# A change to a kernel

A Trainium2 kernel in Tile. Each change is traced through the code before it is run; then its result is given, and at the end why.

## The inputs

From the reference program:

~~~python
D_MODEL = 1024
BATCH = 1
SEQ = 2048
DEPTH = 2
CHUNK = 64
MIX_WIDTH = D_MODEL
ATT_HEADS = 8
ATT_HEAD_DIM = 64
ATT_WIDTH = ATT_HEADS * ATT_HEAD_DIM
LEFT_CHUNKS = 8
BAND = (LEFT_CHUNKS + 1) * CHUNK
REL_CLIP = 256
RET_HEADS = 4
RET_HEAD_DIM = 128
RET_WIDTH = RET_HEADS * RET_HEAD_DIM
SPLIT_WIDTHS = (ATT_WIDTH, ATT_WIDTH, ATT_WIDTH, ATT_WIDTH,
                RET_WIDTH, RET_WIDTH, RET_WIDTH, RET_WIDTH)
IN_WIDTH = sum(SPLIT_WIDTHS)
EPS = 1e-6
ROPE_BASE = 10000.0
NEG_INF = -1e30
kernel_name = "hybrid_chunked_attn_retention"
_drawn_inputs = setup_inputs
def setup_inputs(seed: int = 0) -> dict:
    key = jax.random.key(seed)
    kx, kg, ki, ko, kb, kf = jax.random.split(key, 6)
    x = jax.random.normal(kx, (BATCH, SEQ, D_MODEL), jnp.float32)
    positions = jnp.arange(SEQ, dtype=jnp.int32)
    norm_gain = 1.0 + 0.02 * jax.random.normal(kg, (DEPTH, D_MODEL), jnp.float32)
    w_in = jax.random.normal(ki, (DEPTH, D_MODEL, IN_WIDTH), jnp.float32) * D_MODEL ** -0.5
    w_out = jax.random.normal(ko, (DEPTH, MIX_WIDTH, D_MODEL), jnp.float32) * MIX_WIDTH ** -0.5
    rel_bias = 0.1 * jax.random.normal(kb, (DEPTH, ATT_HEADS, 2 * REL_CLIP + 1), jnp.float32)
    final_gain = 1.0 + 0.02 * jax.random.normal(kf, (D_MODEL,), jnp.float32)
    return {"x": x, "positions": positions, "norm_gain": norm_gain, "w_in": w_in,
            "w_out": w_out, "rel_bias": rel_bias, "final_gain": final_gain}
def setup_inputs(seed=0):
    import zlib
    import numpy as np
    out = dict(_drawn_inputs(seed))
    spreads = {}
    factors = {'rel_bias': 8.0, 'final_gain': 2.703}
    for name, (base, spread) in spreads.items():
        noise = np.random.default_rng([zlib.crc32(name.encode()), seed]).standard_normal(out[name].shape)
        drawn = base * np.exp(spread * noise) if base else spread * noise
        out[name] = __import__('jax').numpy.asarray(drawn.astype(out[name].dtype))
    for name, factor in factors.items():
        out[name] = (out[name] * factor).astype(out[name].dtype)
    return out
~~~

## The kernel

This version passes the check below.

~~~python
from contextlib import ExitStack
import concourse.bass as bass
import concourse.tile as tile
from concourse import mybir
from concourse.masks import make_identity
from concourse._compat import with_exitstack
F16 = mybir.dt.float16
BF16 = mybir.dt.bfloat16
F32 = mybir.dt.float32
I32 = mybir.dt.int32
AF = mybir.ActivationFunctionType
ALU = mybir.AluOpType
AX = mybir.AxisListType
PSUM = bass.MemoryType.PSUM
DRAM = bass.MemoryType.DRAM
P = 128
EPS = 1e-6
SQRT_HALF_PI = 1.5707963267948966
RELW = 767
NEG = -1e20
@with_exitstack
def hybrid_trunk(ctx: ExitStack, tc: tile.TileContext, x, pos, gain, w_in, w_out, rel, fgain,
                 invf, dmask, dcol, out):
    nc = tc.nc
    SEQ, D = x.shape
    DEPTH = w_in.shape[0]
    KT = D // P
    NT = SEQ // P
    NS = SEQ // 512
    NSW = 4
    act, dve, pool, pe, sp = nc.scalar, nc.vector, nc.gpsimd, nc.tensor, nc.sync
    E = mybir.EngineType
    cp = ctx.enter_context(tc.tile_pool(name="cp", bufs=1))
    b1 = ctx.enter_context(tc.tile_pool(name="b1", bufs=1))
    b2 = ctx.enter_context(tc.tile_pool(name="b2", bufs=2))
    b3 = ctx.enter_context(tc.tile_pool(name="b3", bufs=3))
    hp = ctx.enter_context(tc.tile_pool(name="hp", bufs=NS))
    w4 = ctx.enter_context(tc.tile_pool(name="w4", bufs=5))
    gp = ctx.enter_context(tc.tile_pool(name="gp", bufs=5))
    dp = ctx.enter_context(tc.tile_pool(name="dp", bufs=1, space=DRAM))
    psD = ctx.enter_context(tc.tile_pool(name="psD", bufs=2, space=PSUM))
    psS = ctx.enter_context(tc.tile_pool(name="psS", bufs=1, space=PSUM))
    psR = ctx.enter_context(tc.tile_pool(name="psR", bufs=2, space=PSUM))
    ctx.enter_context(tc.manual_schedule(engines={E.PE, E.DVE, E.Activation, E.Pool}))
    warm = cp.tile([P, 1], F32, tag="warm", name="warm")
    pool.memset(warm, 0.0)
    act.activation(warm, warm, AF.Exp)
    ones = cp.tile([P, P], BF16, tag="ones", name="ones")
    pool.memset(ones, 1.0)
    ident = cp.tile([P, P], F32, tag="ident", name="ident")
    make_identity(nc, ident)
    mhalf = cp.tile([P, 1], F32, tag="mhalf", name="mhalf")
    pool.memset(mhalf, -0.5)
    gsb = cp.tile([P, DEPTH * KT], F32, tag="gsb", name="gsb")
    invf_sb = cp.tile([P, 1], F32, tag="invf", name="invf_sb")
    msk = cp.tile([P, 4, P], F32, tag="msk", name="msk")
    dcs = cp.tile([P, 12], F32, tag="dcs", name="dcs")
    y_d = [dp.tile([P, D], F32, tag=f"y_d{t}", name=f"y_d{t}") for t in range(NT)]
    x_d = [dp.tile([P, D], F32, tag=f"x_d{t}", name=f"x_d{t}") for t in range(NT)]
    tab_d = [dp.tile([2, P, 512], F32, tag=f"tab{n}", name=f"tab{n}") for n in range(NS)]
    TWO_PI = 6.283185307179586
    P1 = TWO_PI * 4096.0
    PA, PB, PC, PD = 25600.0, 134.0, 1.921875, 84.0 / 16384.0
    PE_ = P1 - PA - PB - PC - PD
    QA = 6.28125
    QB = round((TWO_PI - QA) * 2.0 ** 21) / 2.0 ** 21
    QC = TWO_PI - QA - QB
    MAGIC = 12582912.0
    PI_CL = 3.14159250259399414
    def tables(n):
        T = n
        pi = b1.tile([P, 256], I32, tag="raw", name=f"pi{n}")
        for hf in range(2):
            o = n * 512 + hf * 256
            sp.dma_start(pi[hf * 64:(hf + 1) * 64, :], pos[None, o:o + 256].to_broadcast([64, 256]))
        wk = w4.tile([P, 4, 256], F32, tag="w4", name=f"rtw{T}")
        ang, k, r, k2 = (wk[:, i, :] for i in range(4))
        dve.tensor_copy(ang, pi)
        dve.tensor_scalar(ang, ang, invf_sb[:, 0:1], None, op0=ALU.mult)
        def rnd(dst, src, mul):
            dve.tensor_scalar(dst, src, mul, MAGIC, op0=ALU.mult, op1=ALU.add)
            dve.tensor_scalar(dst, dst, -MAGIC, None, op0=ALU.add)
        def sub(dst, kk, c):
            dve.scalar_tensor_tensor(out=dst, in0=kk, scalar=-c, in1=dst, op0=ALU.mult, op1=ALU.add)
        rnd(k, ang, 1.0 / P1)
        for c in (PA, PB, PC):
            sub(ang, k, c)
        yield
        dve.scalar_tensor_tensor(out=r, in0=k, scalar=-(PD + PE_), in1=ang, op0=ALU.mult, op1=ALU.add)
        rnd(k2, r, 1.0 / TWO_PI)
        sub(ang, k2, QA)
        sub(ang, k, PD)
        sub(ang, k2, QB)
        sub(ang, k, PE_)
        sub(ang, k2, QC)
        yield
        dve.tensor_scalar(ang, ang, PI_CL, -PI_CL, op0=ALU.min, op1=ALU.max)
        dve.tensor_scalar(k, ang, SQRT_HALF_PI, -TWO_PI, op0=ALU.is_gt, op1=ALU.mult)
        dve.scalar_tensor_tensor(out=k, in0=ang, scalar=SQRT_HALF_PI, in1=k, op0=ALU.add, op1=ALU.add)
        dve.tensor_scalar(k, k, PI_CL, -PI_CL, op0=ALU.min, op1=ALU.max)
        act.activation(r, ang, AF.Sin)
        act.activation(k2, k, AF.Sin)
        dve.tensor_scalar(ang, r, -1.0, None, op0=ALU.mult)
        yield
        for hf in range(2):
            sl = slice(hf * 64, hf * 64 + 64)
            cs = slice(hf * 256, hf * 256 + 256)
            sp.dma_start(tab_d[n][0, 0:64, cs], k2[sl, :])
            sp.dma_start(tab_d[n][0, 64:128, cs], k2[sl, :])
            sp.dma_start(tab_d[n][1, 0:64, cs], ang[sl, :])
            sp.dma_start(tab_d[n][1, 64:128, cs], r[sl, :])
        tab_done[0] = True
        yield
    def pow2_scale(mx, lo, nm):
        e = b2.tile([P, 1], I32, tag="p2e", name=f"e{nm}")
        s = b2.tile([P, 1], I32, tag="p2s", name=f"s{nm}", bufs=8)
        i = b2.tile([P, 1], I32, tag="p2i", name=f"i{nm}", bufs=24)
        if lo is not None:
            dve.tensor_scalar(mx, mx, lo, None, op0=ALU.max)
        dve.tensor_scalar(e, mx.bitcast(I32), 0x7F800000, None, op0=ALU.bitwise_and)
        dve.tensor_scalar(i, e, float(14 << 23), None, op0=ALU.subtract)
        dve.tensor_scalar(s, e, -1.0, float(268 << 23), op0=ALU.mult, op1=ALU.add)
        return s.bitcast(F32), i.bitcast(F32)
    def mul_cols(tag, a, b, c, nm, bufs=4):
        t_ = b2.tile([P, 1], F32, tag=tag, name=f"{tag}{nm}", bufs=bufs)
        if b is None:
            pool.tensor_scalar(t_, a, c, None, op0=ALU.mult)
        else:
            pool.tensor_scalar(t_, a, c, None, op0=ALU.mult)
            pool.tensor_tensor(t_, t_, b, op=ALU.mult)
        return t_
    hT = {}
    def rms(xt, scale, nm, junk, on_dve=False):
        ss = b2.tile([P, 1], F32, tag="ss", name=f"ss{nm}")
        if on_dve:
            dve.tensor_tensor_reduce(out=junk, in0=xt, in1=xt, scale=1.0, scalar=0.0, op0=ALU.mult, op1=ALU.add,
                                     accum_out=ss)
        else:
            act.activation(junk, xt, AF.Square, accum_out=ss)
        dve.tensor_scalar(ss, ss, 1.0 / (D * scale * scale), EPS / (scale * scale), op0=ALU.mult, op1=ALU.add)
        rs = b2.tile([P, 1], F32, tag="rs", name=f"rs{nm}")
        pool.tensor_tensor(rs, ss, mhalf, op=ALU.pow)
        return rs
    def norm(l, t, xt, xr, psum, on_dve=False):
        n, a = divmod(t, 4)
        if a == 0:
            hT[l, n] = (hp.tile([P, KT, 512], F16, tag="hTh", name=f"hTh{l}_{n}"),
                        hp.tile([P, KT, 512], F16, tag="hTl", name=f"hTl{l}_{n}"))
        hh, hl = hT[l, n]
        nm = f"n{l}_{t}"
        if xr is None:
            rs = rms(xt, 1024.0, nm, psS.tile([P, D], F32, tag=psum, name=f"pj{nm}"), on_dve)
            xr = xt
        else:
            rs = rms(xt, 1024.0, nm, xr, on_dve)
        yield
        act.activation(xr, xt, AF.Copy, scale=rs[:, 0:1])
        yield
        pt = psS.tile([P, KT, P], F32, tag=psum, name=f"pt{nm}")
        transpose_split(xr, hh[:, :, a * P:(a + 1) * P], hl[:, :, a * P:(a + 1) * P], pt)
        yield
    def transpose_split(src, dh, dl, pt):
        for kt in range(KT):
            pe.transpose(pt[:, kt, :], src[:, kt * P:(kt + 1) * P], ident)
        act.activation(dh, pt, AF.Copy)
        dve.tensor_tensor(dl, pt, dh, op=ALU.subtract)
    TSEC = (0, 1, 4, 5)
    VSEC = (2, 6, 3, 7)
    def load_sec(src, nm, halves=False):
        v = src.rearrange("(k p) c -> p k c", p=P)
        if not halves:
            st = w4.tile([P, KT, P], F32, tag="w4", name=f"st{nm}")
            sp.dma_start(st, v)
            return [(st, 0, KT)]
        h = KT // 2
        st = [b2.tile([P, h, P], F32, tag=("rot2", "rot3")[i], name=f"st{nm}_{i}") for i in range(2)]
        for i in range(2):
            sp.dma_start(st[i], v[:, i * h:(i + 1) * h, :])
        return [(st[i], i * h, (i + 1) * h) for i in range(2)]
    def gained(sts, l, on_dve=False):
        eng = dve if on_dve else pool
        for (st, k0, k1) in sts:
            eng.tensor_tensor(st, st, gsb[:, l * KT + k0:l * KT + k1, None].to_broadcast([P, k1 - k0, P]), op=ALU.mult)
    def absmax(sts, nm):
        m1 = b2.tile([P, len(sts)], F32, tag="m1", name=f"m1{nm}", bufs=4)
        for i, (st, k0, k1) in enumerate(sts):
            dve.tensor_reduce(m1[:, i:i + 1], st.rearrange("p k c -> p (k c)"), axis=AX.X, op=ALU.max,
                              apply_absolute_value=True)
        if len(sts) == 2:
            dve.tensor_tensor(m1[:, 0:1], m1[:, 0:1], m1[:, 1:2], op=ALU.max)
        return m1[:, 0:1]
    def lowp(m1, nm):
        mb = b2.tile([P, 1], BF16, tag="mb", name=f"mb{nm}", bufs=4)
        dve.tensor_copy(mb, m1)
        return mb
    def allsum(mb, nm):
        ps = psR.tile([P, 512], F32, tag="small", name=f"ms{nm}")
        pe.matmul(ps[:, 0:1], ones, mb, start=True, stop=True)
        m2 = b2.tile([P, 1], F32, tag="m2", name=f"m2{nm}")
        dve.tensor_scalar(m2, ps[:, 0:1], 2.0 ** -20, None, op0=ALU.max)
        return m2
    def convert(sts, dh, dl, s_):
        for (st, k0, k1) in sts:
            act.activation(dh[:, k0:k1, :], st, AF.Copy, scale=s_[:, 0:1])
        yield
        for (st, k0, k1) in sts:
            dve.scalar_tensor_tensor(out=dl[:, k0:k1, :], in0=st, scalar=s_[:, 0:1], in1=dh[:, k0:k1, :],
                                     op0=ALU.mult, op1=ALU.subtract)
        yield
    class Grp:
        tdone = 0
        vdone = 0
    def prep_T(l, s, g, halves=False):
        nm = f"T{l}_{s}"
        g.h = b3.tile([P, 4, KT, P], F16, tag="wh", name=f"wh{nm}")
        g.l = b3.tile([P, 4, KT, P], F16, tag="wl", name=f"wl{nm}")
        sv, iv = [None] * 4, [None] * 4
        c0 = s * P
        sts = [load_sec(w_in[l, :, TSEC[0] * 512 + c0:TSEC[0] * 512 + c0 + P], f"{nm}0", halves)]
        yield
        for j in range(4):
            if j < 3:
                o = TSEC[j + 1] * 512 + c0
                sts.append(load_sec(w_in[l, :, o:o + P], f"{nm}{j + 1}", halves))
            gained(sts[j], l, (l, s, j) == (0, 0, 0))
            yield
            yield
            m1 = lowp(absmax(sts[j], f"{nm}{j}"), f"{nm}{j}")
            yield
            yield
            m = allsum(m1, f"{nm}{j}")
            sv[j], iv[j] = pow2_scale(m, None, f"{nm}{j}")
            yield from convert(sts[j], g.h[:, j], g.l[:, j], sv[j])
            g.tdone = j + 1
            if j == 1:
                g.negc = mul_cols("negc", iv[0], iv[1], -(2.0 ** 9), nm)
                g.cinv = mul_cols("cinv", sv[0], sv[1], 2.0 ** -9, nm)
            if j == 2:
                g.urq = mul_cols("urq", iv[2], None, 2.0 ** -10, nm)
            if j == 3:
                g.urk = mul_cols("urk", iv[3], None, 2.0 ** -10, nm)
    def prep_V(l, s, g):
        nm = f"V{l}_{s}"
        g.vh = b3.tile([P, KT, 512], F16, tag="wh", name=f"wh{nm}")
        g.vl = b3.tile([P, KT, 512], F16, tag="wl", name=f"wl{nm}")
        c0 = s * P
        sts = []
        def ld(j):
            o = VSEC[j] * 512 + c0
            sts.append(load_sec(w_in[l, :, o:o + P], f"{nm}{j}"))
        def cv(j, s_):
            return convert(sts[j], g.vh[:, :, j * P:(j + 1) * P], g.vl[:, :, j * P:(j + 1) * P], s_)
        ld(0)
        ld(1)
        yield
        iv = [None] * 3
        for j in range(2):
            gained(sts[j], l)
            yield
            yield
            m1 = lowp(absmax(sts[j], f"{nm}{j}"), f"{nm}{j}")
            yield
            yield
            m = allsum(m1, f"{nm}{j}")
            sv, iv[j] = pow2_scale(m, None, f"{nm}{j}")
            yield from cv(j, sv)
            ld(2 + j)
        gained(sts[2], l)
        yield
        yield
        m2 = absmax(sts[2], f"{nm}2")
        gained(sts[3], l)
        yield
        yield
        m3 = absmax(sts[3], f"{nm}3")
        dve.tensor_tensor(m2, m2, m3, op=ALU.max)
        m2 = lowp(m2, f"{nm}2")
        yield
        yield
        m = allsum(m2, f"{nm}2")
        sv, iv[2] = pow2_scale(m, None, f"{nm}2")
        g.urv = mul_cols("urv", iv[1], None, 2.0 ** -10, nm)
        g.ugh = mul_cols("ugh", iv[2], None, 2.0 ** -11, nm)
        g.ka = mul_cols("ka", iv[0], iv[2], 2.0 ** -19, nm)
        gk = mul_cols("gqk", iv[2], dcs[:, 4 + s:5 + s], 2.0 ** -11, nm)
        dve.tensor_tensor(gk, gk, gk, op=ALU.mult)
        dve.reciprocal(gk, gk)
        g.ra = mul_cols("ra", gk, dcs[:, 8 + s:9 + s], 1.0, nm)
        g.re = mul_cols("re", gk, None, EPS, nm)
        yield from cv(2, sv)
        yield from cv(3, sv)
        g.vdone = 4
    def prep_Omax(l, go):
        nm = f"O{l}"
        mm = b2.tile([P, 1], F32, tag="omax", name=f"omax{nm}")
        st = load_sec(w_out[l, :, 0:P], f"{nm}m0")
        for j in range(KT):
            yield
            m1 = absmax(st, f"{nm}m{j}")
            if j + 1 < KT:
                st = load_sec(w_out[l, :, (j + 1) * P:(j + 2) * P], f"{nm}m{j + 1}")
            if j == 0:
                dve.tensor_copy(mm, m1)
            else:
                dve.tensor_tensor(mm, mm, m1, op=ALU.max)
        mm = lowp(mm, nm)
        yield
        yield
        m = allsum(mm, nm)
        sv, iv = pow2_scale(m, None, nm)
        go.os = b2.tile([P, 1], F32, tag="o_s", name=f"o_s{l}")
        go.oi = b2.tile([P, 1], F32, tag="o_i", name=f"o_i{l}")
        dve.tensor_copy(go.os, sv)
        dve.tensor_copy(go.oi, iv)
        yield
    def prep_O(l, c, g, go):
        nm = f"O{l}_{c}"
        g.vh = b3.tile([P, KT, 512], F16, tag="wh", name=f"wh{nm}")
        g.vl = b3.tile([P, KT, 512], F16, tag="wl", name=f"wl{nm}")
        sts = [load_sec(w_out[l, :, c * 512:c * 512 + P], f"{nm}0")]
        yield
        for j in range(4):
            if j < 3:
                o = c * 512 + (j + 1) * P
                sts.append(load_sec(w_out[l, :, o:o + P], f"{nm}{j + 1}"))
            yield from convert(sts[j], g.vh[:, :, j * P:(j + 1) * P], g.vl[:, :, j * P:(j + 1) * P], go.os)
    toep = {}
    def bias_scratch(l, s):
        for hh in range(2):
            h = 2 * s + hh
            d = dp.tile([P * RELW], F32, tag=f"toep{l}_{h}", name=f"toep{l}_{h}")
            sp.dma_start(d.rearrange("(p w) -> p w", w=RELW),
                         rel[l * 8 + h:l * 8 + h + 1, :].to_broadcast([P, RELW]))
            toep[l, h] = d
        yield
    def bias_tiles(l, s, g):
        g.bias = []
        for hh in range(2):
            h = 2 * s + hh
            bt = b3.tile([P, 640], F32, tag="bias", name=f"bias{l}_{h}", bufs=4)
            sp.dma_start(bt, toep[l, h][127:127 + P * (RELW - 1)].rearrange("(p w) -> p w", w=RELW - 1)[:, 0:640])
            pool.memset(bt[0:64, 576:640], NEG)
            pool.memset(bt[64:128, 0:64], NEG)
            dve.tensor_scalar(bt, bt, g.cinv[:, 0:1], None, op0=ALU.mult)
            g.bias.append(bt)
            yield
    ring = {"pend": None}
    deferred = []
    def later(k, fn):
        deferred.append([k, fn])
    def tick():
        due = []
        for d in deferred:
            d[0] -= 1
            if d[0] <= 0:
                due.append(d)
        for d in due:
            deferred.remove(d)
            d[1]()
    class St:
        pass
    def dense_T(l, s, n, g, st):
        hh, hl = hT[l, n]
        nm = f"{l}_{s}_{n}"
        st.tabc = b1.tile([P, 512], F32, tag="tabc", name=f"tabc{nm}")
        st.tabs = b1.tile([P, 512], F32, tag="tabs", name=f"tabs{nm}")
        for j in range(4):
            if j == 2:
                while (l, s, n) == (0, 0, 0) and not tab_done[0]:
                    pull(1)
                sp.dma_start(st.tabc, tab_d[n][0])
                sp.dma_start(st.tabs, tab_d[n][1])
            ps = psD.tile([P, 512], F32, tag="dense", name=f"dT{nm}_{j}")
            while g.tdone <= j:
                pull(1)
            if (l, s, n, j) == (0, 0, 0, 0):
                for a in range(4):
                    cs = slice(a * P, (a + 1) * P)
                    yield
                    m = 0
                    for kt in range(KT):
                        for (w_, h_) in ((g.h, hh), (g.h, hl), (g.l, hh)):
                            pe.matmul(ps[:, cs], w_[:, j, kt, :], h_[:, kt, cs], start=(m == 0), stop=(m == 23))
                            m += 1
            m = 24 if (l, s, n, j) == (0, 0, 0, 0) else 0
            for kt in range(KT if m == 0 else 0):
                for (w_, h_) in ((g.h, hh), (g.h, hl), (g.l, hh)):
                    pe.matmul(ps, w_[:, j, kt, :], h_[:, kt, :], start=(m == 0), stop=(m == 23))
                    m += 1
                    if m in (8, 16):
                        yield
            if j == 0:
                st.q = b2.tile([P, 2, 512], F16, tag="q", name=f"q{nm}")
                qh = b1.tile([P, 512], F16, tag="qh", name=f"qh{nm}")
                ql = b1.tile([P, 512], F16, tag="ql", name=f"ql{nm}")
                act.activation(qh, ps, AF.Copy, scale=2.0 ** -16)
                dve.scalar_tensor_tensor(out=ql, in0=ps, scalar=2.0 ** -16, in1=qh, op0=ALU.mult, op1=ALU.subtract)
                sp.dma_start(st.q[0:64, 0, :], qh[0:64, :])
                sp.dma_start(st.q[64:128, 1, :], qh[64:128, :])
                sp.dma_start(st.q[64:128, 0, :], ql[0:64, :])
                sp.dma_start(st.q[0:64, 1, :], ql[64:128, :])
            elif j == 1:
                st.k = b3.tile([P, 2, 512], F16, tag="k", name=f"k{nm}")
                st.kl = b3.tile([P, 512], F16, tag="kl", name=f"kl{nm}")
                kh = b1.tile([P, 512], F16, tag="qh", name=f"kh{nm}")
                act.activation(kh, ps, AF.Copy, scale=2.0 ** -16)
                dve.scalar_tensor_tensor(out=st.kl, in0=ps, scalar=2.0 ** -16, in1=kh, op0=ALU.mult, op1=ALU.subtract)
                for hx in range(2):
                    for half in range(2):
                        sp.dma_start(st.k[half * 64:half * 64 + 64, hx, :], kh[hx * 64:hx * 64 + 64, :])
            else:
                u = g.urq if j == 2 else g.urk
                raw = b1.tile([P, 512], F32, tag="raw", name=f"raw{nm}_{j}")
                swp = b1.tile([P, 512], F32, tag="swp", name=f"swp{nm}_{j}")
                rot = b2.tile([P, 512], F32, tag=f"rot{j}", name=f"rot{nm}_{j}")
                act.activation(raw, ps, AF.Copy, scale=u[:, 0:1])
                sp.dma_start(swp[0:64, :], raw[64:128, :])
                sp.dma_start(swp[64:128, :], raw[0:64, :])
                def mul(rot=rot, raw=raw, swp=swp):
                    pool.tensor_tensor(rot, raw, st.tabc, op=ALU.mult)
                    pool.tensor_tensor(swp, swp, st.tabs, op=ALU.mult)
                def add(rot=rot, swp=swp):
                    dve.tensor_tensor(rot, rot, swp, op=ALU.add)
                later(1, mul)
                later(3, add)
                if j == 2:
                    st.rq = rot
                else:
                    st.rk = rot
            yield
    def dense_V(l, s, n, g, st):
        hh, hl = hT[l, n]
        nm = f"{l}_{s}_{n}"
        st.vh = b3.tile([P, 4, P], F16, tag="vh", name=f"vh{nm}")
        st.vl = b3.tile([P, 4, P], F16, tag="vl", name=f"vl{nm}")
        st.rv, st.g = [], []
        while g.vdone < 4:
            pull(1)
        for a in range(4):
            ps = psD.tile([P, 512], F32, tag="dense", name=f"dV{nm}_{a}")
            m = 0
            for kt in range(KT):
                for (w_, h_) in ((g.vh, hh), (g.vl, hh), (g.vh, hl)):
                    pe.matmul(ps, h_[:, kt, a * P:(a + 1) * P], w_[:, kt, :], start=(m == 0), stop=(m == 23))
                    m += 1
                    if m in (8, 16):
                        yield
            rv = gp.tile([P, P], F32, tag="rv", name=f"rv{nm}_{a}")
            gt = gp.tile([P, 256], F32, tag="gt", name=f"gt{nm}_{a}")
            act.activation(st.vh[:, a, :], ps[:, 0:P], AF.Copy, scale=2.0 ** -16)
            act.activation(gt, ps[:, 256:512], AF.Tanh, scale=g.ugh[:, 0:1])
            act.activation(rv, ps[:, P:256], AF.Copy, scale=g.urv[:, 0:1])
            dve.scalar_tensor_tensor(out=st.vl[:, a, :], in0=ps[:, 0:P], scalar=2.0 ** -16, in1=st.vh[:, a, :],
                                     op0=ALU.mult, op1=ALU.subtract)
            dve.scalar_tensor_tensor(out=gt, in0=gt, scalar=1.0, in1=ps[:, 256:512], op0=ALU.add, op1=ALU.mult)
            st.rv.append(rv)
            st.g.append(gt)
            yield
    def attention(l, s, n, g, st, prev):
        units = []
        for a in range(4):
            for hx in range(2):
                units.append((a, hx))
        ya = {}
        def qk(a, hx):
            u = St()
            u.a, u.hx = a, hx
            nm = f"{l}_{s}_{n}_{a}_{hx}"
            u.nm = nm
            w1 = (4 - a) * P if n > 0 else 0
            w2 = (a + 1) * P
            u.W = w1 + w2
            base = 512 - w1
            S = psS.tile([P, 1024], F32, tag="S", name=f"S{nm}")
            cs = slice(a * P, (a + 1) * P)
            pieces = []
            if w1:
                pieces.append((prev, a * P, 512, base))
            pieces.append((st, 0, w2, 512))
            r = slice(hx * 64, hx * 64 + 64)
            for (q_, c0, c1, o) in pieces:
                pe.matmul(S[:, o:o + c1 - c0], st.q[:, hx, cs], q_.k[:, hx, c0:c1], start=True, stop=False)
            for (q_, c0, c1, o) in pieces:
                pe.matmul(S[:, o:o + c1 - c0], st.q[r, hx, cs], q_.kl[r, c0:c1], start=False, stop=True)
            sb = b1.tile([P, 640], F32, tag="sb", name=f"sb{nm}")
            nm_ = b2.tile([P, 1], F32, tag="nmx", name=f"nmx{nm}")
            dve.tensor_tensor_reduce(out=sb[:, 0:u.W], in0=S[:, base:512 + w2], in1=g.bias[hx][:, 640 - u.W:640],
                                     scale=g.negc[:, 0:1], scalar=3.0e38, op0=ALU.add, op1=ALU.min, accum_out=nm_)
            u.p = b1.tile([P, 640], F32, tag="p", name=f"p{nm}")
            u.l = b2.tile([P, 1], F32, tag="l", name=f"l{nm}")
            act.activation(u.p[:, 0:u.W], sb[:, 0:u.W], AF.Exp, bias=nm_[:, 0:1], scale=-1.0, accum_out=u.l)
            return u
        def tp(u):
            nb = u.W // P
            pt = psS.tile([P, KT, P], F32, tag="pt", name=f"pt{u.nm}")
            for b in range(nb):
                pe.transpose(pt[:, b, :], u.p[:, b * P:(b + 1) * P], ident)
            u.ph = b1.tile([P, 5, P], F16, tag="ph", name=f"ph{u.nm}")
            u.pl = b1.tile([P, 5, P], F16, tag="pl", name=f"pl{u.nm}")
            u.r = b2.tile([P, 1], F32, tag="rl", name=f"rl{u.nm}")
            dve.reciprocal(u.r, u.l)
            dve.tensor_tensor(u.r, u.r, g.ka, op=ALU.mult)
            act.activation(u.ph[:, 0:nb, :], pt[:, 0:nb, :], AF.Copy, scale=2.0 ** 14)
            dve.scalar_tensor_tensor(out=u.pl[:, 0:nb, :], in0=pt[:, 0:nb, :], scalar=2.0 ** 14, in1=u.ph[:, 0:nb, :],
                                     op0=ALU.mult, op1=ALU.subtract)
        def pv(u):
            nb = u.W // P
            t = 4 * n + u.a
            o = psR.tile([P, 512], F32, tag="small", name=f"o{u.nm}")
            vs = slice(u.hx * 64, u.hx * 64 + 64)
            for b in range(nb):
                tk = t - nb + 1 + b
                q_ = st if tk // 4 == n else prev
                a_ = tk % 4
                pe.matmul(o[:, 0:64], u.ph[:, b, :], q_.vh[:, a_, vs], start=(b == 0), stop=False)
                pe.matmul(o[:, 0:64], u.ph[:, b, :], q_.vl[:, a_, vs], start=False, stop=False)
                pe.matmul(o[:, 0:64], u.pl[:, b, :], q_.vh[:, a_, vs], start=False, stop=(b == nb - 1))
            if u.hx == 0:
                ya[u.a] = b2.tile([P, P], F32, tag="ya", name=f"ya{u.nm}")
            y = ya[u.a]
            dve.scalar_tensor_tensor(out=y[:, vs], in0=o[:, 0:64], scalar=u.r[:, 0:1], in1=st.g[u.a][:, vs],
                                     op0=ALU.mult, op1=ALU.mult)
            if u.hx == 1:
                sp.dma_start(y_d[t][:, s * P:(s + 1) * P], y)
        ret = retention(l, s, n, g, st)
        for i, (a, hx) in enumerate(units):
            u = qk(a, hx)
            yield
            if ring["pend"] is not None:
                ring["pend"]()
            if i % 2 == 1:
                next(ret, None)
            yield
            tp(u)
            if i % 2 == 0:
                next(ret, None)
            ring["pend"] = lambda u=u: pv(u)
            yield
    def retention(l, s, n, g, st):
        for a in range(4):
            t = 4 * n + a
            nm = f"{l}_{s}_{t}"
            cs = slice(a * P, (a + 1) * P)
            last = t == NT - 1
            r1 = psR.tile([P, 512], F32, tag="small", name=f"r1{nm}")
            pe.matmul(r1[:, 0:P], st.rk[:, cs], st.rq[:, cs], start=True, stop=True)
            dT = b1.tile([P, P], F32, tag="dT", name=f"dT{nm}")
            if not last:
                pe.transpose(r1[:, P:2 * P], st.rk[:, cs], ident)
                kt_ = b1.tile([P, P], F32, tag="ktok", name=f"ktok{nm}")
                act.activation(kt_, r1[:, P:2 * P], AF.Copy, scale=dcs[:, s:s + 1])
            dve.tensor_tensor(dT, r1[:, 0:P], msk[:, s, :], op=ALU.mult)
            yield
            r2 = psR.tile([P, 512], F32, tag="small", name=f"r2{nm}")
            pe.matmul(r2[:, 0:P], dT, st.rv[a], start=True, stop=(t == 0))
            if t > 0:
                pe.matmul(r2[:, 0:P], st.rq[:, cs], ring["state"], start=False, stop=True)
            if not last:
                pe.matmul(r2[:, P:2 * P], kt_, st.rv[a], start=True, stop=True)
                ns = b2.tile([P, P], F32, tag="state", name=f"state{nm}")
                if t > 0:
                    dve.scalar_tensor_tensor(out=ns, in0=ring["state"], scalar=(1.0 - 2.0 ** (-5 - s)) ** P,
                                             in1=r2[:, P:2 * P], op0=ALU.mult, op1=ALU.add)
                else:
                    dve.tensor_copy(ns, r2[:, P:2 * P])
                ring["state"] = ns
            ss = b2.tile([P, 1], F32, tag="rss", name=f"rss{nm}")
            sq = b1.tile([P, P], F32, tag="rsq", name=f"rsq{nm}")
            act.activation(sq, r2[:, 0:P], AF.Square, accum_out=ss)
            dve.tensor_scalar(ss, ss, g.ra[:, 0:1], g.re[:, 0:1], op0=ALU.mult, op1=ALU.add)
            pool.tensor_tensor(ss, ss, mhalf, op=ALU.pow)
            def fin(t=t, a=a, r2=r2, ss=ss, nm=nm):
                y = b2.tile([P, P], F32, tag="yr", name=f"yr{nm}")
                dve.scalar_tensor_tensor(out=y, in0=r2[:, 0:P], scalar=ss[:, 0:1], in1=st.g[a][:, P:256],
                                         op0=ALU.mult, op1=ALU.mult)
                sp.dma_start(y_d[t][:, 512 + s * P:512 + (s + 1) * P], y)
            later(1, fin)
            yield
    def y_load(l, t):
        u = St()
        u.nm = f"y{l}_{t}"
        u.t = t
        u.y = w4.tile([P, D], F32, tag="w4", name=f"yy{u.nm}")
        sp.dma_start(u.y, y_d[t])
        return u
    def x_load(l, u):
        u.x = w4.tile([P, D], F32, tag="w4", name=f"xx{u.nm}")
        sp.dma_start(u.x, x[u.t * P:(u.t + 1) * P, :] if l == 0 else x_d[u.t])
    def y_scale(u, go):
        m = b2.tile([P, 1], F32, tag="ym", name=f"ym{u.nm}")
        dve.tensor_reduce(m, u.y, axis=AX.X, op=ALU.max, apply_absolute_value=True)
        sy, iy = pow2_scale(m, 2.0 ** -80, u.nm)
        act.activation(u.y, u.y, AF.Copy, scale=sy[:, 0:1])
        u.sc = b2.tile([P, 1], F32, tag="osc", name=f"osc{u.nm}")
        dve.tensor_tensor(u.sc, iy, go.oi, op=ALU.mult)
    def y_split(u):
        u.h = b1.tile([P, KT, P], F16, tag=("raw", "tabc")[u.t % 2], name=f"yh{u.nm}")
        u.lo = b1.tile([P, KT, P], F16, tag=("swp", "tabs")[u.t % 2], name=f"yl{u.nm}")
        transpose_split(u.y, u.h, u.lo, psS.tile([P, KT, P], F32, tag="pt", name=f"pt{u.nm}"))
    def final(t, xt):
        junk = psS.tile([P, D], F32, tag="S", name=f"fj{t}")
        rs = rms(xt, 1.0, f"f{t}", junk)
        yield
        dve.scalar_tensor_tensor(out=xt, in0=xt, scalar=rs[:, 0:1], in1=ring["fg"], op0=ALU.mult, op1=ALU.mult)
        sp.dma_start(out[t * P:(t + 1) * P, :], xt)
        yield
        yield
    def wout(l, go, gc, us):
        pnorm = None
        for t in range(NT):
            u = us[t]
            for i in range(6):
                c = i // 3
                if i == 0 and t + 1 < NT:
                    y_scale(us[t + 1], go)
                if i == 1 and ring["pend"] is not None and ring["att_done"]:
                    ring["pend"]()
                    ring["pend"] = None
                if i in (1, 3) and pnorm is not None:
                    next(pnorm)
                if i == 1 and t + 1 < NT:
                    x_load(l, us[t + 1])
                if i == 3 and t + 1 < NT:
                    y_split(us[t + 1])
                if i == 4 and t + 2 < NT:
                    us.append(y_load(l, t + 2))
                if i == 5 and pnorm is not None:
                    next(pnorm)
                if i % 3 == 0:
                    ps = psD.tile([P, 512], F32, tag="dense", name=f"dO{l}_{t}_{c}")
                for m in range(8 * (i % 3), 8 * (i % 3) + 8):
                    kt, w = divmod(m, 3)
                    h_, w_ = ((u.h, gc[c].vh), (u.h, gc[c].vl), (u.lo, gc[c].vh))[w]
                    pe.matmul(ps, h_[:, kt, :], w_[:, kt, :], start=(m == 0), stop=(m == 23))
                if i % 3 == 2:
                    xs = u.x[:, c * 512:(c + 1) * 512]
                    dve.scalar_tensor_tensor(out=xs, in0=ps, scalar=u.sc[:, 0:1], in1=xs, op0=ALU.mult, op1=ALU.add)
                if i < 5:
                    yield
            if l + 1 < DEPTH:
                sp.dma_start(x_d[t], u.x)
                pnorm = norm(l + 1, t, u.x, None, "S")
            else:
                pnorm = final(t, u.x)
            yield
        if pnorm is not None:
            for _ in pnorm:
                pass
        yield
    bg = []
    def push(gen, steps):
        bg.append([gen, steps])
    def pull(k):
        for _ in range(k):
            assert bg or k > 100
            while bg:
                try:
                    next(bg[0][0])
                    bg[0][1] -= 1
                    break
                except StopIteration:
                    bg.pop(0)
    def drain(gen):
        for _ in gen:
            pass
    groups = {}
    def grp(l, s):
        if (l, s) not in groups:
            groups[l, s] = Grp()
        return groups[l, s]
    def run(gen, att, thirds):
        left = thirds
        for _ in gen:
            tick()
            if att[0] is not None and next(att[0], att) is att:
                att[0] = None
            ring["att_done"] = att[0] is None
            todo = sum(max(b[1], 0) for b in bg)
            if todo == 0 and bg:
                todo = 1
            if bg:
                pull(-(-todo // max(left, 1)))
            left -= 1
    tab_done = [False]
    def norms_from_input(ts):
        for t in ts:
            xt = w4.tile([P, D], F32, tag="w4", name=f"xin{t}")
            sp.dma_start(xt, x[t * P:(t + 1) * P, :])
            sq = w4.tile([P, D], F32, tag="w4", name=f"sq{t}")
            yield
            yield from norm(0, t, xt, sq, "pt")
    xa = b3.tile([P, 2, D], F32, tag="wh", name="xa")
    xb = b3.tile([P, 2, D], F32, tag="wl", name="xb")
    xs0 = [xa[:, 0, :], xa[:, 1, :], xb[:, 0, :], xb[:, 1, :]]
    sp.dma_start(xs0[0], x[0:P, :])
    g00 = grp(0, 0)
    pT = prep_T(0, 0, g00)
    next(pT)
    sp.dma_start(gsb, gain)
    for t in range(1, 4):
        sp.dma_start(xs0[t], x[t * P:(t + 1) * P, :])
    n0 = norm(0, 0, xs0[0], w4.tile([P, D], F32, tag="w4", name="sqp0"), "pt", True)
    next(n0)
    next(n0)
    for _ in range(4):
        next(pT)
    next(n0)
    while g00.tdone < 1:
        next(pT)
    sp.dma_start(invf_sb, invf)
    sp.dma_start(msk, dmask)
    sp.dma_start(dcs, dcol)
    def start():
        for t in range(1, 4):
            yield from norm(0, t, xs0[t], w4.tile([P, D], F32, tag="w4", name=f"sqp{t}"), ("pt", "S")[t % 2], True)
        yield
    states = {}
    st0 = St()
    states[0, 0, 0] = st0
    d0 = dense_T(0, 0, 0, g00, st0)
    next(d0)
    next(d0)
    sg = start()
    for t in range(1, 4):
        next(sg)
        next(sg)
        next(sg)
        next(d0)
    push(pT, 17)
    push(prep_V(0, 0, g00), 22)
    push(tables(0), 4)
    push(bias_scratch(0, 0), 1)
    push(bias_tiles(0, 0, g00), 2)
    for n in range(1, NS):
        push(norms_from_input(range(4 * n, 4 * n + 4)), 16)
        push(tables(n), 4)
    att = [None]
    for l in range(DEPTH):
        gO = [Grp(), Grp()]
        go = Grp()
        for s in range(NSW):
            g = grp(l, s)
            for n in range(NS):
                first = (l, s, n) == (0, 0, 0)
                if not first:
                    st = St()
                    states[l, s, n] = st
                    dT = dense_T(l, s, n, g, st)
                else:
                    st, dT = st0, d0
                if n == 0 and not first:
                    push(bias_scratch(l, s), 1)
                    push(bias_tiles(l, s, g), 2)
                if n == min(1, NS - 1):
                    if s + 1 < NSW:
                        push(prep_T(l, s + 1, grp(l, s + 1)), 25)
                    else:
                        push(prep_O(l, 0, gO[0], go), 9)
                if n == min(2, NS - 1) and s == 0:
                    push(prep_Omax(l, go), 11)
                run(dT, att, 24)
                if n == NS - 1:
                    if s + 1 < NSW:
                        push(prep_V(l, s + 1, grp(l, s + 1)), 22)
                    else:
                        push(prep_O(l, 1, gO[1], go), 9)
                run(dense_V(l, s, n, g, st), att, 12)
                if att[0] is not None:
                    drain(att[0])
                att = [attention(l, s, n, g, st, states.get((l, s, n - 1)))]
        pull(1000)
        if l + 1 == DEPTH:
            ring["fg"] = b3.tile([P, D], F32, tag="wh", name="fg")
            sp.dma_start(ring["fg"], fgain.to_broadcast([P, D]))
        us = [y_load(l, 0)]
        x_load(l, us[0])
        us.append(y_load(l, 1))
        y_scale(us[0], go)
        y_split(us[0])
        wo = wout(l, go, gO, us)
        run((next(wo) for _ in range(30)), att, 30)
        if l + 1 < DEPTH:
            push(prep_T(l + 1, 0, grp(l + 1, 0), True), 25)
        run(wo, att, 6 * NT - 30)
        pull(1000)
        if l + 1 < DEPTH:
            push(prep_V(l + 1, 0, grp(l + 1, 0)), 22)
def _consts():
    import numpy as np
    i64 = np.arange(64, dtype=np.float32)
    lin = i64 * np.float32(1.0 / 63.0)
    lin[-1] = 1.0
    inv = np.float32(1.0) / (10000.0 ** lin.astype(np.float64)).astype(np.float32)
    invf = np.concatenate([inv, inv]).astype(np.float32)[:, None]
    g = 1.0 - 2.0 ** (-5.0 - np.arange(4, dtype=np.float64))
    sc = 128.0 ** -0.5
    j = np.arange(128)[:, None]
    i = np.arange(128)[None, :]
    dmask = np.zeros((128, 4, 128))
    dcol = np.zeros((128, 12))
    p = np.arange(128)
    for h in range(4):
        m = g[h] ** (np.abs(i - j) - (i + 1.0)) * sc
        dmask[:, h] = np.where(j // 64 <= i // 64, m, 0.0)
        dcol[:, h] = g[h] ** (127.0 - p) * sc
        dcol[:, 4 + h] = g[h] ** (p + 1.0)
        dcol[:, 8 + h] = g[h] ** (2.0 * (p + 1.0)) / 128.0
    return invf, dmask.astype(np.float32), dcol.astype(np.float32)
def arrays_of(inputs):
    import numpy as np
    x = np.ascontiguousarray(inputs["x"])
    a = {"x": x[0], "pos": np.ascontiguousarray(inputs["positions"])}
    gain = np.asarray(inputs["norm_gain"])
    dep, d = gain.shape
    a["gain"] = np.ascontiguousarray(gain.reshape(dep, d // 128, 128).transpose(2, 0, 1).reshape(128, -1))
    a["w_in"] = np.ascontiguousarray(inputs["w_in"])
    a["w_out"] = np.ascontiguousarray(inputs["w_out"])
    rb = np.asarray(inputs["rel_bias"]).reshape(dep * 8, 513)
    a["rel"] = np.ascontiguousarray(np.concatenate([np.repeat(rb[:, 512:], 383, axis=1), rb[:, :128:-1]], axis=1))
    a["fgain"] = np.ascontiguousarray(inputs["final_gain"]).reshape(1, -1)
    a["invf"], a["dmask"], a["dcol"] = _consts()
    return a
def kernel(**inputs):
    import numpy as _np
    import concourse.bacc as _bacc
    import concourse.tile as _tile
    from concourse import mybir as _mybir
    from concourse.bass_utils import run_bass_kernel_spmd as _run
    nc = _bacc.Bacc("TRN2", target_bir_lowering=False, num_devices=1)
    arrays, args = {}, []
    for name, a in arrays_of(inputs).items():
        arrays[f"in_{name}_dram"] = a
        args.append(nc.dram_tensor(f"in_{name}_dram", a.shape, _mybir.dt.from_np(a.dtype), kind="ExternalInput").ap())
    shape = arrays["in_x_dram"].shape
    args.append(nc.dram_tensor("out_0_dram", shape, _mybir.dt.from_np(_np.dtype("float32")), kind="ExternalOutput").ap())
    with _tile.TileContext(nc) as tc:
        hybrid_trunk(tc, *args)
    r = _run(nc, [arrays], core_ids=[0])
    return r.results[0]["out_0_dram"][None]
~~~

## The check

Each version is built for the chip and then run in the instruction-level simulator with its race detector on. The run must end, and the outputs must be finite and agree with the reference within bounds. A version can fail by a data race, a semaphore race, a deadlock, NaN or inf, wrong values, a read of memory that it has not written, or a refusal by the build. The simulator fills memory that was never written with NaN and refuses most reads of bytes that still belong to an earlier tile. Tile gives a tile its slot at its first write; tiles of one tag take their slots in the order in which the code first writes them, while other ready work may be reordered; a deadlock over slots is found when the kernel is built.

## Change 1, to the kernel above

~~~diff
--- before.py
+++ after.py
@@ -228,6 +228,7 @@
             m1 = lowp(absmax(sts[j], f"{nm}{j}"), f"{nm}{j}")
             yield
             yield
+            yield
             m = allsum(m1, f"{nm}{j}")
             sv[j], iv[j] = pow2_scale(m, None, f"{nm}{j}")
             yield from convert(sts[j], g.h[:, j], g.l[:, j], sv[j])
@@ -261,6 +262,7 @@
             m1 = lowp(absmax(sts[j], f"{nm}{j}"), f"{nm}{j}")
             yield
             yield
+            yield
             m = allsum(m1, f"{nm}{j}")
             sv, iv[j] = pow2_scale(m, None, f"{nm}{j}")
             yield from cv(j, sv)
@@ -275,6 +277,7 @@
         m3 = absmax(sts[3], f"{nm}3")
         dve.tensor_tensor(m2, m2, m3, op=ALU.max)
         m2 = lowp(m2, f"{nm}2")
+        yield
         yield
         yield
         m = allsum(m2, f"{nm}2")
@@ -605,27 +608,37 @@
         sp.dma_start(out[t * P:(t + 1) * P, :], xt)
         yield
         yield
+    def wout_first(l, go, us):
+        us.append(y_load(l, 0))
+        x_load(l, us[0])
+        us.append(y_load(l, 1))
+        for _ in range(3):
+            yield
+        y_scale(us[0], go)
+        yield
+        yield
+        y_split(us[0])
+        y_scale(us[1], go)
+        yield
     def wout(l, go, gc, us):
         pnorm = None
         for t in range(NT):
             u = us[t]
             for i in range(6):
                 c = i // 3
-                if i == 0 and t + 1 < NT:
-                    y_scale(us[t + 1], go)
                 if i == 1 and ring["pend"] is not None and ring["att_done"]:
                     ring["pend"]()
                     ring["pend"] = None
-                if i in (1, 3) and pnorm is not None:
+                if i in (1, 3, 5) and pnorm is not None:
                     next(pnorm)
                 if i == 1 and t + 1 < NT:
                     x_load(l, us[t + 1])
                 if i == 3 and t + 1 < NT:
                     y_split(us[t + 1])
-                if i == 4 and t + 2 < NT:
-                    us.append(y_load(l, t + 2))
-                if i == 5 and pnorm is not None:
-                    next(pnorm)
+                    if t + 2 < NT:
+                        us.append(y_load(l, t + 2))
+                if i == 5 and t + 2 < NT:
+                    y_scale(us[t + 2], go)
                 if i % 3 == 0:
                     ps = psD.tile([P, 512], F32, tag="dense", name=f"dO{l}_{t}_{c}")
                 for m in range(8 * (i % 3), 8 * (i % 3) + 8):
@@ -683,12 +696,17 @@
             left -= 1
     tab_done = [False]
     def norms_from_input(ts):
+        xt = {}
+        def ld(t):
+            if t in ts:
+                xt[t] = w4.tile([P, D], F32, tag="w4", name=f"xin{t}")
+                sp.dma_start(xt[t], x[t * P:(t + 1) * P, :])
+        ld(ts[0])
+        yield
         for t in ts:
-            xt = w4.tile([P, D], F32, tag="w4", name=f"xin{t}")
-            sp.dma_start(xt, x[t * P:(t + 1) * P, :])
-            sq = w4.tile([P, D], F32, tag="w4", name=f"sq{t}")
-            yield
-            yield from norm(0, t, xt, sq, "pt")
+            ld(t + 1)
+            yield
+            yield from norm(0, t, xt[t], w4.tile([P, D], F32, tag="w4", name=f"sq{t}"), "pt")
     xa = b3.tile([P, 2, D], F32, tag="wh", name="xa")
     xb = b3.tile([P, 2, D], F32, tag="wl", name="xb")
     xs0 = [xa[:, 0, :], xa[:, 1, :], xb[:, 0, :], xb[:, 1, :]]
@@ -702,7 +720,7 @@
     n0 = norm(0, 0, xs0[0], w4.tile([P, D], F32, tag="w4", name="sqp0"), "pt", True)
     next(n0)
     next(n0)
-    for _ in range(4):
+    for _ in range(5):
         next(pT)
     next(n0)
     while g00.tdone < 1:
@@ -726,14 +744,11 @@
         next(sg)
         next(sg)
         next(d0)
-    push(pT, 17)
-    push(prep_V(0, 0, g00), 22)
+    push(pT, 21)
+    push(prep_V(0, 0, g00), 25)
     push(tables(0), 4)
     push(bias_scratch(0, 0), 1)
     push(bias_tiles(0, 0, g00), 2)
-    for n in range(1, NS):
-        push(norms_from_input(range(4 * n, 4 * n + 4)), 16)
-        push(tables(n), 4)
     att = [None]
     for l in range(DEPTH):
         gO = [Grp(), Grp()]
@@ -751,20 +766,28 @@
                 if n == 0 and not first:
                     push(bias_scratch(l, s), 1)
                     push(bias_tiles(l, s, g), 2)
+                if (l, s) == (0, 0):
+                    if n > 0:
+                        push(tables(n), 4)
+                    if n + 1 < NS:
+                        push(norms_from_input(range(4 * n + 4, 4 * n + 8)), 17)
                 if n == min(1, NS - 1):
                     if s + 1 < NSW:
-                        push(prep_T(l, s + 1, grp(l, s + 1)), 25)
+                        push(prep_T(l, s + 1, grp(l, s + 1)), 29)
                     else:
                         push(prep_O(l, 0, gO[0], go), 9)
                 if n == min(2, NS - 1) and s == 0:
                     push(prep_Omax(l, go), 11)
-                run(dT, att, 24)
+                run(dT, att, 13 if (s, n) == (0, 0) else 24)
                 if n == NS - 1:
                     if s + 1 < NSW:
-                        push(prep_V(l, s + 1, grp(l, s + 1)), 22)
+                        push(prep_V(l, s + 1, grp(l, s + 1)), 25)
                     else:
                         push(prep_O(l, 1, gO[1], go), 9)
-                run(dense_V(l, s, n, g, st), att, 12)
+                if n == NS - 1 and s == NSW - 1:
+                    us = []
+                    push(wout_first(l, go, us), 6)
+                run(dense_V(l, s, n, g, st), att, 24 if n == NS - 1 and s < NSW - 1 else 12)
                 if att[0] is not None:
                     drain(att[0])
                 att = [attention(l, s, n, g, st, states.get((l, s, n - 1)))]
@@ -772,19 +795,18 @@
         if l + 1 == DEPTH:
             ring["fg"] = b3.tile([P, D], F32, tag="wh", name="fg")
             sp.dma_start(ring["fg"], fgain.to_broadcast([P, D]))
-        us = [y_load(l, 0)]
-        x_load(l, us[0])
-        us.append(y_load(l, 1))
-        y_scale(us[0], go)
-        y_split(us[0])
         wo = wout(l, go, gO, us)
         run((next(wo) for _ in range(30)), att, 30)
         if l + 1 < DEPTH:
             push(prep_T(l + 1, 0, grp(l + 1, 0), True), 25)
-        run(wo, att, 6 * NT - 30)
+        run((next(wo) for _ in range(6 * NT - 30 - 6)), att, 6 * NT - 30 - 6)
         pull(1000)
         if l + 1 < DEPTH:
-            push(prep_V(l + 1, 0, grp(l + 1, 0)), 22)
+            pV = prep_V(l + 1, 0, grp(l + 1, 0))
+            next(pV)
+        run(wo, att, 6)
+        if l + 1 < DEPTH:
+            push(pV, 24)
 def _consts():
     import numpy as np
     i64 = np.arange(64, dtype=np.float32)
~~~

### Trace

1. The diff in order.
 - prep_T and prep_V: one more `yield` between `lowp` and `allsum` (tags `mb`, `m1`, psR `small`).
 - New generator `wout_first`: loads y0, x0, y1 (tag `w4`, 5 slots), scales y0, splits y0 (tags `raw`, `swp`, psS `pt`), scales y1.
 - `wout`: `y_scale` moves from `i == 0` for t+1 to `i == 5` for t+2 (tags `ym`, `p2e`, `p2s`, `p2i`, `osc`); `y_load(l, t + 2)` moves from `i == 4` to `i == 3`.
 - `norms_from_input`: x loaded one tile ahead (`w4`), 17 steps.
 - Startup: `range(5)`, push counts 21 and 25.
 - Main loop: `tables(n)` and the norms are pushed per n; thirds are 13 or 24 for dense_T and 24 or 12 for dense_V; `wout_first` is pushed in the last dense_V.
 - Tail: `wout` runs as 30 + 60 + rest, and `prep_V` of the next layer starts before the last output tile.

2. Extra yields. Does the startup still reach the same point? prep_T now passes one load yield, then per j two yields, three yields and two from convert: 7 per j, so 1 + 28 = 29. The startup's first `next(pT)`, five more and the `while g00.tdone < 1` loop bring it into j=1; about 21 steps remain. `mb` has 4 slots and is read by `allsum` of the same j. This closes.

3. norms_from_input. Does the look-ahead overrun `w4`? First writes go xin4, xin5, sq4, xin6, sq5, xin7, sq6, sq7. The sixth, xin7, takes xin4's slot. xin4 is last read by `act.activation(xr, xt, AF.Copy...)` in norm(4), emitted before `ld(7)` is reached at t=6. `if t in ts` stops at the range's end. The yield count is 1 + 4·(1+3) = 17, which matches the push.

4. Are hT and tab ready at n=1? The norms of n=1 are pushed at n=0, and d0 has 9 yields left, with 21+25+4+1+2+17 = 70 steps pulled at ceil(70/13) = 6 per yield. The remainder drains over dense_V's 12 yields with `left` 12. `tables(1)` is pushed ahead of the next norms and needs 4 pulls; the load from `tab_d[1]` comes at j=2, after 6 yields. This closes.

5. `w4` inside `wout`. Order of first writes: x(t+1) at i=1, y(t+2) at i=3. At worst y(t+2) waits for the tile five back, x(t-1). x(t-1) is last read by pnorm's third step, the transposes, at i=5 of trip t. Is y(t+2) consumed before that? Its first consumer is `y_scale(us[t + 2], go)` at i=5, and `if i in (1, 3, 5) and pnorm is not None: next(pnorm)` stands above it. The order works. x(t+1) is written after the last reads of x(t-2), by i=5 of trip t-1, and of y(t-1), split in trip t-2. The early prep_V tiles are written after x13 and y14, both finished by the end of trip 14. `w4` closes.

6. `wout_first` and the b1 tags. y_split(us[0]) writes `raw` and `swp`, also used by dense_T j=3 with `later(1, mul)` and `later(3, add)`. `wout_first` sits in the queue behind prep_O and its sixth step falls at the end of dense_V's 12 yields, after those ticks. y_d[0] and y_d[1] for s=3 were stored by attention during n=1. This closes.

7. The small tags of `y_scale`. The writing line is
`u.sc = b2.tile([P, 1], F32, tag="osc", ...)` followed by `dve.tensor_tensor(u.sc, iy, go.oi, op=ALU.mult)`.
No `bufs` is given, and b2 has `bufs=2`, so `osc` has two slots. The reader is
`dve.scalar_tensor_tensor(out=xs, in0=ps, scalar=u.sc[:, 0:1], ...)`, at `i % 3 == 2`, so at i=2 and i=5 of trip t, both from `us[t]`.
Before the change: osc(t+1) was written at i=0 of trip t, needing osc(t-1), whose last read was i=5 of trip t-1, earlier in DVE order. Two slots sufficed.

8. The same tag after the change, run by hand. `wout_first` writes osc0 (slot A), then osc1 (slot B). Trip t=0: i=2 reads osc0 for c=0. At i=5 the body first meets `if i == 5 and t + 2 < NT: y_scale(us[t + 2], go)`, which writes osc2 and needs slot A. Only below that, after the last 8 matmuls, comes the c=1 `scalar_tensor_tensor` reading osc0.
Can slot A be free when osc2 is written? Its release depends on all accessors of osc0, the c=1 read among them, which stands later on the DVE.

9. Could the DVE reorder the two? `ctx.enter_context(tc.manual_schedule(engines={E.PE, E.DVE, E.Activation, E.Pool}))` names the DVE, so the written order is its order, and the Trainium skill's SBUF and PSUM pages give VectorE a strict FIFO queue. The osc2 write therefore waits for an instruction queued behind it on the same engine. The same arrangement recurs at a middle trip (t=7: osc9 wants osc7's slot) and lasts to t=13 (osc15 wants osc13's). No schedule of the free SP queue changes it.

10. Other tags of the same call: `ym` is read at once; `p2i` has 24 slots and iy is read inside y_scale; `p2s` has 8. Only `osc` has a lifetime running past the new write. PSUM tag `S`: pj and pt of pnorm are each finished within their steps, and qk's S within its own. The tail's 30 + 60 steps stop after trip 14, and `run(wo, att, 6)` takes the last 7 yields.

11. Forecast. The `osc` cycle is certain in layer 0's first `wout` trip: a third tile is written into a two-slot tag before the first tile's last read on the same in-order engine. It is met at build time as a deadlock over slots, ahead of any numeric outcome. The other places closed.

Verdict before the run: it deadlocks (chance of passing: 4 in 100).

### Result

The version deadlocked.

~~~text
DeadlockException: Deadlock detected!
Tile bias1_2_16795 (needed by I-16796, InstDMACopy from kernel.py::344) is waiting for a slot of tag 'bias' of pool 'b3' (bufs=4); all of that tag's slots are held by bias0_6_9380, bias0_7_9412, bias1_0_14106, bias1_1_14120.
Tile stT1_01_1_12705 (needed by I-12707, InstDMACopy from kernel.py::178) is waiting for a slot of tag 'rot3' of pool 'b2' (bufs=2); all of that tag's slots are held by rot0_3_3_3_11331, stT1_00_1_12683.
Tile stT1_01_0_12704 (needed by I-12706, InstDMACopy from kernel.py::178) is waiting for a slot of tag 'rot2' of pool 'b2' (bufs=2); all of that tag's slots are held by rot0_3_3_2_11237, stT1_00_0_12682.
Tile xxy0_3_12175 (needed by I-12176, InstDMACopy from kernel.py::591) is waiting for a slot of tag 'w4' of pool 'w4' (bufs=5); all of that tag's slots are held by xxy0_0_11565, xxy0_1_11775, xxy0_2_11970, yyy0_2_11845, yyy0_3_12041.
Tile oscy0_2_11914 (needed by I-11915, InstTensorTensor from kernel.py::598) is waiting for a slot of tag 'osc' of pool 'b2' (bufs=2); all of that tag's slots are held by oscy0_0_11660, oscy0_1_11753.
If the tiles on a line above must be live at the same time, raise bufs= for their tag or give some of them another tag.
  line 858, in kernel: with _tile.TileContext(nc) as tc:
~~~

## Why change 1 failed

Another version passed the same check. Against the failing version:

~~~diff
--- before.py
+++ after.py
@@ -594,7 +594,7 @@
         dve.tensor_reduce(m, u.y, axis=AX.X, op=ALU.max, apply_absolute_value=True)
         sy, iy = pow2_scale(m, 2.0 ** -80, u.nm)
         act.activation(u.y, u.y, AF.Copy, scale=sy[:, 0:1])
-        u.sc = b2.tile([P, 1], F32, tag="osc", name=f"osc{u.nm}")
+        u.sc = b2.tile([P, 1], F32, tag="osc", name=f"osc{u.nm}", bufs=4)
         dve.tensor_tensor(u.sc, iy, go.oi, op=ALU.mult)
     def y_split(u):
         u.h = b1.tile([P, KT, P], F16, tag=("raw", "tabc")[u.t % 2], name=f"yh{u.nm}")
~~~

The moved call causes it. In `wout` the line `if i == 5 and t + 2 < NT:` followed by `y_scale(us[t + 2], go)` stands above the second `dve.scalar_tensor_tensor(out=xs, in0=ps, scalar=u.sc[:, 0:1], ...)` of the same trip.

`wout_first` has already written `osc` for tiles 0 and 1. At t=0, i=5 the third, `oscy0_2`, is to be written, but `b2` gives the tag 2 slots, held by `oscy0_0` and `oscy0_1`. `oscy0_0` is released only after its c=1 read, and that read comes later on the DVE, whose written order is kept because `E.DVE` is in `manual_schedule`. The DVE thus waits for an instruction behind itself. The message names this pair: `oscy0_2_11914` waits, "all of that tag's slots are held by oscy0_0_11660, oscy0_1_11753".

The lines for `w4`, `rot2`, `rot3` and `bias` are likely consequences, since later work cannot proceed.

Before the change osc(t+1) was written at `i == 0`, after osc(t-1)'s last read in trip t-1, so 2 slots sufficed.

`bufs=4` cures it: osc t, t+1 and t+2 are live together, 3 tiles. The deciding rule, slot release after the last access under a fixed engine order, comes from the code and the message.

On a chip. The build stops while the instructions are being ordered, so no program exists and nothing reaches a chip.

The trace in hindsight. The forecast was right. Steps 8 and 9 decided it: osc2 is written above the c=1 read of osc0, with two slots and a fixed DVE order. The message names that tile and those holders.

Step 9 is false in one attribution: "the Trainium skill's SBUF and PSUM pages give VectorE a strict FIFO queue". The PSUM page says it, and so does the TensorE page; the SBUF page does not. The finding does not depend on it, since `manual_schedule` fixes the order.

Step 4's pull rate, "ceil(70/13) = 6 per yield", is also false. Before `run` first divides, `while g.tdone <= j:` has pulled 7 of the 70 steps, so the rate starts at 5, and at j=2 `while (l, s, n) == (0, 0, 0) and not tab_done[0]:` pulls on through `tables(0)`. The step's conclusion stands.

The counts recompute: 29 prep_T yields, 70 pushed steps, 17 norm steps, 97 `wout` yields with 7 left after 90.

The repair changes one line and passes, which settles the closings in steps 2 to 6 and 10 for the simulator.

To carry over. When a software pipeline is made to produce a per-tile scalar one trip earlier, count the tiles of its tag live at the new write, including reads that stand below it in the same trip on the same manually ordered engine, and compare with the tag's `bufs`.
